# Transformer layer with gated convolution, stick-breaking attention and gated feed-forward network

A Trainium2 kernel in Tile, and a series of changes to it. Each change is traced through the code, then its result is given.

The kernel processes 2,048 positions in four groups of 512: the input projection writes queries, keys and value differences to DRAM tiles, a 31-tap causal convolution runs on the vector engine, and attention reads the stored parts back per head and key chunk. Float32 operands are split into a high and a low part, so that most products are sums of float32r matmuls in PSUM banks. Attention turns scores into running products with a reversed scan, transposes them and multiplies them by the value differences. The feed-forward part works on 2-by-2 blocks with precombined sums and reuses the space of closed pools. Traced instructions are collected in a `Graph`, whose list scheduler picks an order per engine that `in_order` pins with manual edges, while data dependencies and slot waits come from the framework's own tracking.

## The inputs

The reference program's inputs, by name, type and shape:

~~~text
x: float32 [1, 2048, 1024]
g_pre_mix: float32 [1, 1024]
w_in: float32 [1, 1024, 2560]
conv_w: float32 [1, 31, 1, 512]
conv_b: float32 [1, 512]
conv_ln_g: float32 [1, 512]
conv_ln_b: float32 [1, 512]
attn_norm_g: float32 [1, 8, 64]
w_out: float32 [1, 1024, 1024]
g_post_mix: float32 [1, 1024]
g_pre_ffn: float32 [1, 1024]
w_gate: float32 [1, 1024, 2816]
w_up: float32 [1, 1024, 2816]
w_down: float32 [1, 2816, 1024]
g_post_ffn: float32 [1, 1024]
~~~

## The kernel

This version passes the check below. Parts that the changes do not touch are left out, as marked.

~~~python
from contextlib import ExitStack
import heapq
from itertools import cycle
import concourse.bass as bass
import concourse.tile as tile
from concourse import mybir
from concourse.masks import make_identity
from concourse._compat import with_exitstack
F32 = mybir.dt.float32
F32R = mybir.dt.float32r
BF16 = mybir.dt.bfloat16
AF = mybir.ActivationFunctionType
ALU = mybir.AluOpType
AX = mybir.AxisListType
PSUM = bass.MemoryType.PSUM
DRAM = bass.MemoryType.DRAM
P = 128
S = 2048
D = 1024
KT = D // P
CH = 512
CB = CH // P
NH = 8
DH = 64
FF = 2816
NF = FF // P
G = 512
NG = S // G
TT = G // P
CW = 31
PAD = CW - 1
EPS = 1e-6
NOM = 8
PLAN = (
# ... lines 35 to 62 left out
ATTN = ((46, 0.0), (850, 1.0))
TAPS = ((30, 0.0), (130, 0.168), (170, 0.25), (280, 0.418), (320, 0.5), (460, 0.668), (500, 0.75), (800, 0.918), (860, 1.0))
SUMS = ((330, 0.0), (900, 1.0))
def at(line, pos):
    for (x0, y0), (x1, y1) in zip(line, line[1:]):
        if pos < x1:
            return y0 + (y1 - y0) * max(pos - x0, 0) / (x1 - x0)
    return line[-1][1]
LAG = 4
TAPLAG = 8
FOLD = 3
BACK = 5
class Side:
    def __init__(self, gen, scale=1.0, makes=()):
        self.gen = gen
        self.makes = set(makes)
        self.scale = scale
        self.pos = 0.0
        self.wait = None
        self.over = False
    def step(self):
        if self.over or (self.wait is not None and not self.wait()):
            return False
# ... lines 86 to 96 left out
    def reach(self, pos):
        while self.pos < pos and self.step():
            pass
# ... lines 100 to 112 left out
RATE, ISSUE, AHEAD, LAND = 350.0, 450.0, 700.0, 5000.0
LINK = {("DVE", "PE"): 57, ("PE", "Activation"): 70, ("Activation", "DVE"): 33, ("Activation", "PE"): 54,
# ... lines 115 to 117 left out
HOP = 60.0
FLIGHT = 8
ROUNDS = 12
OVER = (("attn", "late"), ("mixed", "ffnt"), ("psum", "fpsum"))
def size_of(dt):
    return 2 if "bfloat16" in str(dt) else 4
def place(a):
    s = str(getattr(a.bass_ap.tensor, "space", DRAM)).split(".")[-1]
    return bass.MemoryType.PSUM if s == bass.MemoryType.PSUM else "SB" if s in ("SB", bass.MemoryType.SB) else bass.MemoryType.DRAM
def width(a):
    n = 1
    for _, c in a.ap[1:]:
        n *= int(c)
    return n
def box(a):
    t = a.bass_ap.tensor
    size = size_of(a.dtype)
    dims = [(int(s), int(n)) for s, n in a.ap]
    row = size_of(t.dtype)
    for n in list(t.shape)[1:]:
        row *= int(n)
    p0, f0 = divmod(int(a.bass_ap.offset), row // size)
    cur = [(f0, f0 + 1)]
    for s, n in sorted((d for d in dims[1:] if d[1] > 1), key=lambda d: abs(d[0])):
        step = abs(s)
        w = cur[-1][1] - cur[0][0]
        back = s * (n - 1) if s < 0 else 0
        low = [(x + back, y + back) for x, y in cur]
        if step <= w * 2 and len(cur) == 1 or n * len(cur) > 16:
            cur = [(low[0][0], low[-1][1] + step * (n - 1))]
        else:
            cur = [(x + step * k, y + step * k) for k in range(n) for x, y in low]
    return p0, p0 + dims[0][1], [(x * size, y * size) for x, y in cur]
def meet(a, b):
    return a[0] < b[1] and b[0] < a[1] and any(x < w and y < z for x, z in a[2] for y, w in b[2])
def holds(a, b):
    return (len(a[2]) == 1 and a[0] <= b[0] and b[1] <= a[1]
            and all(a[2][0][0] <= x and y <= a[2][0][1] for x, y in b[2]))
def cost(i, kind, eng, ins, outs):
    n = width(outs[0])
    if kind == "InstMatmult":
        if size_of(ins[0].dtype) == 4 and not str(ins[0].dtype).endswith("r"):
            return 109, 270
        b = max(width(ins[0]) * 0.443, 109)
        return b, b + 165
    src = [place(a) for a in ins]
    if eng == "Activation":
        b = n * 0.833 + (49 if src[0] == bass.MemoryType.PSUM else 94) + (93 if len(ins) > 1 else 0)
        return b, b + 115
    if eng == "DVE":
        if kind == "InstTensorScalarPtr":
            if i.is_tensor_tensor_scan:
                b = 2.04 * n + 140
            elif i.is_scalar_tensor_tensor:
                b = 1.04 * n + 125
            else:
                b = 1.04 * n + 160 if place(outs[0]) == bass.MemoryType.PSUM else 0.73 * n + 113
        elif kind == "InstBNStatsAggregate":
            b = 93
        elif kind in ("InstTensorReduce", "InstBNStats"):
# ... lines 178 to 189 left out
    return b, b + 65
def in_sbuf(eng, ins, outs):
    return eng == "Pool" or width(outs[0]) >= 128 and all(place(a) == "SB" for a in ins + outs)
class Op:
    def __init__(self, n, ins, eng, dma, busy, late, size, wide):
        self.n, self.ins, self.eng, self.dma, self.wide = n, ins, eng, dma, wide
        self.busy, self.late, self.size = busy, late, size
        self.after, self.behind, self.tiles = set(), set(), set()
class Graph:
# ... lines 199 to 244 left out
    def pool(self, x):
        return self.root[x].tag.split("_")[-2]
    def roots(self, x):
        us = set(self.users[x])
        return [n for n in self.users[x] if not (self.ops[n].after | self.ops[n].behind) & us]
# ... lines 250 to 265 left out
    def forward(self, ops, prio, slots=True):
# ... lines 267 to 293 left out
        def wake(tag):
            if free[tag] and nxt[tag] < len(self.order[tag]):
                for m in parked.pop(self.order[tag][nxt[tag]], ()):
                    heapq.heappush(ready[ops[m].eng], (prio[m], m))
                    look.add(ops[m].eng)
        def grant(o):
            want = {}
            for x in o.tiles:
                if x not in slot:
                    want.setdefault(self.root[x].tag, []).append(x)
            for tag in sorted(want):
                xs = want[tag] = sorted(want[tag], key=turn.get)
                if len(free[tag]) < len(xs) or self.order[tag][nxt[tag]] != xs[0]:
                    parked.setdefault(xs[0], []).append(o.n)
                    return False
            for tag, xs in want.items():
                for x in xs:
                    _, slot[x], came[x] = heapq.heappop(free[tag])
                nxt[tag] += len(xs)
                wake(tag)
            return True
        while ev:
            t = ev[0][0]
            while ev and ev[0][0] <= t + 1e-9:
# ... lines 318 to 324 left out
                if kind == 3:
                    for x in sorted(ops[n].tiles):
# ... lines 327 to 331 left out
                        wake(tag)
                        if nxt[tag] == len(self.order[tag]):
                            for _, k, _ in free[tag]:
                                for up in over.pop((tag, k), ()):
                                    lacks[up] -= 1
                                    if not lacks[up] and up[0] in free:
                                        heapq.heappush(free[up[0]], (t, up[1], None))
                                        wake(up[0])
            while look:
                e = min(look)
                look.remove(e)
                if busy[e] > t + 1e-9:
                    continue
                held = []
                while ready[e]:
                    n = heapq.heappop(ready[e])[1]
                    o = ops[n]
                    if o.dma and len(flight) >= FLIGHT and stop[flight[-FLIGHT]] + HOP > t:
                        held.append((prio[n], n))
                        if len(held) == 1:
                            heapq.heappush(ev, (stop[flight[-FLIGHT]] + HOP, 1, n, ()))
                        if e == "SP":
                            break
                        continue
                    if o.wide and port > t + 1:
                        held.append((prio[n], n))
                        heapq.heappush(ev, (port, 1, n, ()))
                        continue
                    if slots and not grant(o):
                        continue
                    start[n], busy[e] = t, t + o.busy
                    if o.dma:
                        flight.append(n)
                        moved = max(t + AHEAD, moved) + o.size / RATE
                        stop[n] = moved + LAND
                    else:
                        if o.wide:
                            port = busy[e]
                        stop[n] = t + o.late
                    heapq.heappush(ev, (busy[e], 1, n, tuple(iss[n])))
                    for lag, then in fin[n].items():
                        heapq.heappush(ev, (stop[n] + lag, 2, n, tuple(then)))
                    if slots:
                        heapq.heappush(ev, (stop[n] + HOP, 3, n, ()))
                    break
                for h in held:
                    heapq.heappush(ready[e], h)
        assert None not in start
        return start, stop, came
    def backward(self, start, stop, came):
        N = len(self.ops)
        rev = [Op(N - 1 - o.n, None, o.eng, o.dma, o.busy, o.late, o.size, o.wide) for o in self.ops]
        for o in self.ops:
            for p in o.after:
# ... lines 386 to 396 left out
        return [-end[N - 1 - n] for n in range(N)]
    def arrange(self):
        best = last = self.forward(self.ops, range(len(self.ops)))
        for _ in range(ROUNDS):
            last = self.forward(self.ops, self.backward(*last))
            if max(last[1]) < max(best[1]):
                best = last
        self.start = best[0]
ONLY = mybir.DependencyInfo(mybir.DependencyClass.NoSync, mybir.DependencyReason.SCHED_ONLY)
HELD = mybir.DependencyInfo(mybir.DependencyClass.Sync, mybir.DependencyReason.ANTI)
def in_order(tc, g, later):
    prev = {}
    for o in sorted(g.ops, key=lambda o: g.start[o.n]):
        if o.eng in prev:
            tc.add_manual_dep(o.ins, prev[o.eng].ins.name, ONLY)
# ... lines 412 to 419 left out
    for i in later:
        for a in i.outs:
# ... lines 422 to 424 left out
            for e, m in ends[t.tag].items():
                tc.add_manual_dep(i, g.ops[m].ins.name, ONLY if e == str(i.engine).split(".")[-1] else HELD)
@with_exitstack
def layer_kernel(ctx: ExitStack, tc: tile.TileContext, x, xT, g_pre_mix, w_in, conv_w, conv_b, ln_g, ln_b,
                 attn_g, w_out, g_post_mix, g_pre_ffn, w_gate, w_up, w_down, g_post_ffn, out):
    nc = tc.nc
    cp = ctx.enter_context(tc.tile_pool(name="consts", bufs=1))
    dp = ctx.enter_context(tc.tile_pool(name="scratch", bufs=1, space=DRAM))
    cc = ctx.enter_context(tc.tile_pool(name="mixconsts", bufs=1))
    sp = ctx.enter_context(tc.tile_pool(name="small", bufs=2))
    wp = ctx.enter_context(tc.tile_pool(name="weights", bufs=2))
    rp = ctx.enter_context(tc.tile_pool(name="rows", bufs=3))
    mm = ctx.enter_context(tc.tile_pool(name="mm", bufs=2, space=PSUM))
    idr = cp.tile([P, P], F32R, name="idr")
    id32 = idr.bitcast(F32)
    nhalf = cp.tile([P, 8], F32, name="nhalf")
    nc.gpsimd.memset(nhalf, -0.5)
    rstd1 = cp.tile([P, S // P], F32, name="rstd1")
    rstd2 = cp.tile([P, S // P], F32, name="rstd2")
    hd = [dp.tile([P, D], F32, name=f"hd{t}") for t in range(S // P)]
    waiting = []
    def const(pool, name, src, shape):
        t = pool.tile(shape, F32, name=name)
        waiting.append((t, src))
        return t
    def load_consts(n):
        for t, src in waiting[:n]:
            nc.sync.dma_start(t, src)
        del waiting[:n]
    gpm = const(cp, "gpm", g_pre_mix, [P, KT])
    def bank(name):
        return mm.tile([P, G], F32, tag="mm", name=name)
    def ev(name, dt=F32, n=G):
        return rp.tile([P, n], dt, tag="ev", name=name, bufs=4)
    def row(name):
        return rp.tile([P, D], F32, tag="row", name=name, bufs=4)
    def gain(src):
        t = rp.tile([P, D], F32, tag="gain", name="gain", bufs=1)
        nc.sync.dma_start(t, src.partition_broadcast(P))
        return t
    def rstd_of(dst, ss, n, tag="ms", bufs=4):
        w = dst.shape[-1]
        m = sp.tile([P, 8], F32, tag=tag, name=tag, bufs=bufs)
        nc.gpsimd.tensor_scalar(m[:, 0:w], ss, 1.0 / n, EPS, ALU.mult, ALU.add)
        nc.gpsimd.tensor_tensor(dst, m[:, 0:w], nhalf[:, 0:w], ALU.pow)
    def rms_of(dst, src, junk=None):
        ss = sp.tile([P, 1], F32, tag="ss", name="ss", bufs=4)
        nc.scalar.activation(ev("junk", BF16, D) if junk is None else junk, src, AF.Square, accum_out=ss)
        rstd_of(dst, ss, D)
    kept = {}
    def load_w(w):
        src, n = w
        H = wp.tile([P, D], F32R, tag="wH", name="wH", bufs=3)
        L = wp.tile([P, D], F32R, tag="wL", name="wL", bufs=3)
        key = id(src), n
        raw = wp.tile([P, D], F32, tag="raw", name="raw")
# ... lines 481 to 486 left out
        kept[key] = dp.tile([P, D], F32, name=f"wL_{len(kept)}")
        nc.sync.dma_start(kept[key], L.bitcast(F32))
        return H, L
    def half_w(w):
        src, n = w
        r = wp.tile([P, D], F32, tag="raw", name="raw")
        H = wp.tile([P, D], F32R, tag="wH", name="wH", bufs=3)
        L = wp.tile([P, D], F32R, tag="wL", name="wL", bufs=3)
# ... lines 495 to 499 left out
        def __init__(self, srcs, ahead=2, load=load_w):
            self.srcs = list(srcs)
            self.load = load
            self.tiles = []
            self.n = 0
            self.ahead = ahead
        def next(self):
            while len(self.tiles) < min(self.n + 1 + self.ahead, len(self.srcs)):
                self.tiles.append(self.load(self.srcs[len(self.tiles)]))
            self.n += 1
            return self.tiles[self.n - 1]
    def split(ps, H, L):
        nc.scalar.activation(H, ps, AF.Copy)
        nc.vector.tensor_tensor(L, ps, H.bitcast(F32), ALU.subtract)
# ... lines 514 to 522 left out
    def to_col(rows, k, Hs, Ls, g, banks=bank):
# ... lines 524 to 526 left out
        H = Hs[k // 4][:, k % 4, :]
# ... lines 528 to 530 left out
    A = ExitStack()
    M = ExitStack()
    edge = ctx.enter_context(tc.tile_pool(name="edge", bufs=1, side="right"))
    nc.gpsimd.memset(edge.tile([P, 56], F32, name="edge"), 0.0)
    cm = M.enter_context(tc.tile_pool(name="mixed", bufs=1, side="right"))
    xp = ctx.enter_context(tc.tile_pool(name="acts", bufs=1))
    C = ExitStack()
    fup = C.enter_context(tc.tile_pool(name="sums", bufs=1))
    vp = C.enter_context(tc.tile_pool(name="conv", bufs=1))
    ap = A.enter_context(tc.tile_pool(name="attn", bufs=2))
    pp = A.enter_context(tc.tile_pool(name="psum", bufs=2, space=PSUM))
    cw = const(cc, "cw", conv_w, [P, CB, CW])
    small4 = cc.tile([P, 4, CB], F32, name="small4")
# ... lines 544 to 546 left out
    gpf = const(cc, "gpf", g_pre_ffn, [P, KT])
    ident = ev("ident")[:, 0:P]
    make_identity(nc, ident)
    nc.vector.tensor_copy(idr, ident)
    lower = ap.tile([P, G], F32, name="lower", bufs=1)
    nc.gpsimd.memset(lower, 0.0)
    nc.gpsimd.affine_select(lower, lower, pattern=[[1, G]], compare_op=ALU.not_equal, fill=1.0, base=P + 1 - G,
                            channel_multiplier=-1)
    vlast = cc.tile([P, 48], F32, name="vlast")
    nc.gpsimd.memset(vlast, 0.0)
    one = cc.tile([P, 1], F32, name="one")
    nc.gpsimd.memset(one, 1.0)
    gl = []
    for c in range(CB):
        t = vp.tile([P, PAD + G], F32, name=f"glu{c}")
        nc.gpsimd.memset(t[:, 0:PAD], 0.0)
        gl.append(t)
    qd = {}
    kd = {}
    vd = {}
    vsd = [dp.tile([P, S + 1], F32, name=f"vs{c}") for c in range(CB)]
    for g in range(NG):
        for h in range(NH):
            qd[h, g] = dp.tile([2, DH, G], F32R, name=f"qd{h}_{g}")
            kd[h, g] = dp.tile([P, G], F32R, name=f"kd{h}_{g}")
        for p in range(CB):
            vd[p, g] = dp.tile([P, 2, G], F32R, name=f"vd{p}_{g}")
    done = set()
    class need:
        def __init__(self, *what):
            self.what = what
        def __call__(self):
            return all(w in done for w in self.what)
        def lacks(self):
            return {w[0] for w in self.what if w not in done}
    xs = {}
    rows = {}
    def scaled(T):
        r = row("xrow")
        nc.sync.dma_start(r, x[T * P:(T + 1) * P, :])
        rs = sp.tile([P, 1], F32, tag="rs", name="rs", bufs=4)
        rms_of(rs, r)
        nc.vector.tensor_scalar(r, r, rs, None, ALU.mult)
        rows[T] = r
    rbs = {}
    def stats(T):
        r = row("xrow")
        nc.sync.dma_start(r, x[T * P:(T + 1) * P, :])
        rms_of(rstd1[:, T:T + 1], r, r)
        done.add(("stats", T))
    def turned(T):
        g, kp = divmod(T, TT)
        if kp == 0:
# ... lines 600 to 604 left out
            rb = fup.tile([P, G], F32, tag="rb", name="rb")
# ... lines 606 to 613 left out
    def hscaled(T):
        assert ("h", T) in done
        r = row("hrow")
        nc.sync.dma_start(r, hd[T])
        nc.vector.tensor_scalar(r, r, rstd2[:, T:T + 1], None, ALU.mult)
        rows["h", T] = r
    def cols(rs, tiles, g, banks=bank):
        for k in range(KT):
            to_col(rs, k, *tiles, g, banks)
            yield 1
    def prep(g):
        xs[g] = xtiles()
        if g == 0:
            idle = cycle(("z", "at"))
            yield from cols([rows[t] for t in range(TT)], xs[g], gpm,
                            lambda name: pp.tile([P, G], F32, tag=next(idle), name=name))
            return
        Hs, Ls = xs[g]
        for k in range(KT):
            r = rows["x", g * TT + k // 2][:, k % 2, :]
            H = Hs[k // 4][:, k % 4, :]
# ... lines 635 to 637 left out
    def xtiles():
        Hs, Ls = [], []
        for hf in range(2):
            H = xp.tile([P, 4, G], F32R, tag="xH", name="xH", bufs=2)
            L = xp.tile([P, 4, G], F32R, tag="xL", name="xL", bufs=2)
            Hs.append(H)
            Ls.append(L)
        return Hs, Ls
    base = {"val": 0, "gate": CB, "q": 2 * CB, "k": 3 * CB, "v": 4 * CB}
    def inproj(g, order):
        Hs, Ls = xs[g]
        aH = [lambda k: Hs[k // 4][:, k % 4, :]]
        aL = [lambda k: Ls[k // 4][:, k % 4, :]]
        wts = Weights([(w_in, base[kind] + c) for kind, c in order])
        sg = None
        later = None
        for kind, c in order:
            ps = bank("inps")
            dense([ps], *wts.next(), aH, aL)
            if later is not None:
                later()
                later = None
            if kind == "gate":
                sg = ev("sg")
                nc.scalar.activation(sg, ps, AF.Sigmoid)
            elif kind == "val":
                if g > 0:
                    yield need(("taps", g - 1, c))
                    nc.gpsimd.tensor_copy(gl[c][:, 0:PAD], gl[c][:, G:G + PAD])
                nc.vector.tensor_tensor(gl[c][:, PAD:PAD + G], ps, sg, ALU.mult)
            elif kind == "v":
                vs = ev("vs")
                nc.scalar.activation(vs, ps, AF.Copy)
                nc.sync.dma_start(vsd[c][:, g * G + 1:(g + 1) * G + 1], vs)
                step = ev("step")
                nc.gpsimd.tensor_tensor(step[:, 1:G], vs[:, 0:G - 1], vs[:, 1:G], ALU.subtract)
                nc.gpsimd.tensor_tensor(step[:, 0:1], vlast[:, c:c + 1], vs[:, 0:1], ALU.subtract)
                nc.gpsimd.tensor_copy(vlast[:, c:c + 1], vs[:, G - 1:G])
                def later(c=c, vs=step):
                    pt = bank("vps").rearrange("p (t h d) -> p t h d", t=TT, h=2)
                    for t in range(TT):
                        nc.tensor.transpose(pt[:, t, :, :].rearrange("p h d -> p (h d)"), vs[:, t * P:(t + 1) * P],
                                            id32)
                    for h in range(2):
                        vt = ev("vt", F32R)
                        v4 = vt.rearrange("p (t l d) -> p t l d", t=TT, l=2)
                        split(pt[:, :, h, :], v4[:, :, 0, :], v4[:, :, 1, :])
                        nc.sync.dma_start(vd[c, g][:, h, :].bitcast(F32), vt.bitcast(F32))
                    done.add(("v", g, c))
            else:
                H = ev("qkH", F32R)
                L = ev("qkL", F32R)
                split(ps, H, L)
                for h in range(2):
                    hp = slice(h * DH, (h + 1) * DH)
                    if kind == "q":
                        dsts = (qd[2 * c + h, g][0], qd[2 * c + h, g][1])
                    else:
                        dsts = (kd[2 * c + h, g][0:DH, :], kd[2 * c + h, g][DH:P, :])
                    nc.sync.dma_start(dsts[0].bitcast(F32), H[hp, :].bitcast(F32))
                    nc.sync.dma_start(dsts[1].bitcast(F32), L[hp, :].bitcast(F32))
            if kind != "v":
                done.add((kind, g, c))
            yield 1
        if later is not None:
            later()
    conv = {}
    def taps(g):
        acc = conv[g] = vp.tile([P, CB, G], F32, tag="acc", name="acc", bufs=2)
        for c in range(CB):
            yield need(("val", g, c))
            a = pp.tile([P, G], F32, tag="cv", name="cv", bufs=1)
            nc.vector.tensor_scalar(a, gl[c][:, 0:G], cw[:, c, 0:1], cb_[:, c:c + 1], ALU.mult, ALU.add)
            yield 1
            for k in range(1, CW):
                to = acc[:, c, :] if k == CW - 1 else a
                nc.vector.scalar_tensor_tensor(to, gl[c][:, k:k + G], cw[:, c, k:k + 1], a, ALU.mult, ALU.add)
                yield 1
            done.add(("taps", g, c))
# ... lines 717 to 719 left out
    def convnorm(g, acc):
        for t in range(TT):
            ts_ = slice(t * P, (t + 1) * P)
            ps = pp.tile([P, G], F32, tag="cv", name="lps", bufs=1).rearrange("p (c t) -> p c t", c=CB)
            for c in range(CB):
# ... lines 725 to 727 left out
            st = sp.tile([P, 6], F32, tag="st", name="st")
            nc.vector.bn_stats(st, ps.rearrange("p c t -> p (c t)"))
            mv = sp.tile([P, 3], F32, tag="mv", name="mv")
            nc.vector.bn_aggr(mv[:, 0:2], st)
            rstd_of(mv[:, 2:3], mv[:, 1:2], 1, "msc", 2)
            nc.vector.tensor_scalar(y, y, mv[:, 0:1], mv[:, 2:3], ALU.subtract, ALU.mult)
            for _ in range(LAG // 2):
                yield 3
        for c in range(CB):
            ps = pp.tile([P, G], F32, tag="cv", name="cps", bufs=1)
            for t in range(TT):
                nc.tensor.transpose(ps[:, t * P:(t + 1) * P], acc[:, c, t * P:(t + 1) * P], id32)
            s = ev("silu")
            nc.scalar.activation(s, ps, AF.Sigmoid, scale=lng[:, c:c + 1], bias=lnb[:, c:c + 1])
            nc.scalar.activation(acc[:, c, :], ps, AF.Identity, scale=lng[:, c:c + 1], bias=lnb[:, c:c + 1])
# ... lines 743 to 747 left out
    def xtile():
        return [xp.tile([P, 4, G], F32R, tag=tag, name=tag, bufs=2) for tag in ("xH", "xL")]
    def mixed(g, part, tiles=xtile):
        yield need(("attn" if part else "conv", g))
        H, L = mc[g, part] = tiles()
        ms = [ma[g, p] if part else conv[g][:, p, :] for p in range(CB)]
        for k in range(CB):
            nc.scalar.activation(H[:, k, :], ms[k], AF.Copy)
            nc.vector.tensor_tensor(L[:, k, :], ms[k], H[:, k, :].bitcast(F32), ALU.subtract)
        if part:
            done.add(("mix", g))
        yield 1
    ma = {}
    def attn(g):
        heads = {}
        def begin(h):
            QH = ap.tile([P, G], F32R, tag="QH", name="QH")
            QL = ap.tile([P, G], F32R, tag="QL", name="QL")
            for i in range(2):
                hp = slice(i * DH, (i + 1) * DH)
                nc.sync.dma_start(QH[hp, :].bitcast(F32), qd[h, g][0].bitcast(F32))
                nc.sync.dma_start(QL[hp, :].bitcast(F32), qd[h, g][1].bitcast(F32))
            return dict(QH=QH, QL=QL, prev=[lower[:, 0:1]] * TT, o=None)
        def fetch(h, c):
            K = ap.tile([P, G], F32R, tag="K", name="K")
            V = ap.tile([P, G], F32R, tag="V", name="V")
            nc.sync.dma_start(K.bitcast(F32), kd[h, c].bitcast(F32))
            nc.sync.dma_start(V.bitcast(F32), vd[h // 2, c][:, h % 2, :].bitcast(F32))
            return dict(h=h, c=c, K=K, V=V, A=[])
        def scores(u, j):
            hd_ = heads[u["h"]]
            diag = u["c"] == g
            w = (j + 1) * P if diag else G
            K = u["K"]
            z = pp.tile([P, G], F32, tag="z", name="z")
            js = slice(j * P, (j + 1) * P)
            nc.tensor.matmul(z[:, 0:w], hd_["QL"][:, js], K[:, 0:w], start=True, stop=False)
            nc.tensor.matmul(z[:, 0:w], hd_["QH"][:, js], K[:, 0:w], start=False, stop=True)
            om = ap.tile([P, G], F32, tag="om", name="om", bufs=NOM)
            nc.scalar.activation(z[:, 0:w], z[:, 0:w], AF.Sigmoid, scale=-0.125)
            r, zr = (t[:, 0:w][:, ::-1] for t in (om, z))
            if diag:
                nc.vector.tensor_tensor_scan(r, lower[:, G - w:G][:, ::-1], zr, hd_["prev"][j], ALU.add, ALU.mult)
            else:
                nc.vector.tensor_tensor_scan(r, zr, one.to_broadcast([P, w]), hd_["prev"][j], ALU.mult,
                                             ALU.bypass)
            hd_["prev"][j] = om[:, 0:1]
            if w == P and g:
                hd_["prev"][j] = sp.tile([P, 1], F32, tag="pv", name="pv", bufs=2)
                nc.gpsimd.tensor_tensor(hd_["prev"][j], om[:, 0:1], lower[:, G - P - 1:G - P], ALU.add)
            u["A"].append(om)
            return w
        def values(u, b):
            hd_ = heads[u["h"]]
            diag = u["c"] == g
            if hd_["o"] is None:
                hd_["o"] = pp.tile([P, G], F32, tag="o", name="o", bufs=1)
            o = hd_["o"]
            q0 = b * P if diag else 0
            pt = pp.tile([P, G], F32, tag="at", name="at")
            for j in range(q0 // P, TT):
                nc.tensor.transpose(pt[:, j * P:(j + 1) * P], u["A"][j][:, b * P:(b + 1) * P], id32)
            TH = ap.tile([P, G], F32R, tag="TH", name="TH")
            TL = ap.tile([P, G], F32R, tag="TL", name="TL")
# ... lines 812 to 817 left out
        def fold_halves(h):
            p = h // 2
            if h % 2 == 0:
                ot = ap.tile([P, TT, 2, DH], F32, tag="ot", name="ot", bufs=1)
# ... lines 822 to 824 left out
            pf = pp.tile([P, TT, 2, DH], F32, tag="at", name="pf")
# ... lines 826 to 828 left out
            if h % 2 == 1:
                o3 = ot.rearrange("p t h d -> p (t h) d")
                sq = ap.tile([P, 2 * TT, DH], F32, tag="oT", name="sq", bufs=1)
                nc.scalar.activation(sq, o3, AF.Square)
                ss = sp.tile([P, 2, 8], F32, tag="ss8", name="ss8")
# ... lines 834 to 836 left out
        def back(h):
            p = h // 2
            ot = pair[p]
            pt = pp.tile([P, G], F32, tag="at", name="po")
            for j in range(TT):
                nc.tensor.transpose(pt[:, j * P:(j + 1) * P], ot[:, j, :, :].rearrange("p h d -> p (h d)"), id32)
            m = cm.tile([P, G], F32, tag=f"ma{p}", name="ma", bufs=2)
# ... lines 844 to 848 left out
        for n in range(len(units) + 1):
# ... lines 850 to 869 left out
            if last is not None and last["c"] == 0:
                h = last["h"]
                oT = ap.tile([P, G], F32, tag="oT", name="oT", bufs=1)
                nc.scalar.activation(oT, heads[h]["o"], AF.Copy)
                if h % 2 == 0:
                    vsh = ap.tile([P, G], F32, tag="vsh", name="vsh", bufs=1)
# ... lines 876 to 892 left out
    def outproj(g, part):
        H, L = mc[g, part]
        if not part:
            ys[g] = big()
        wts = Weights([(w_out, CB * e + 2 * part + i) for e in range(2) for i in range(2)])
        for e in range(2):
            es = slice(e * G, (e + 1) * G)
            ws = [wts.next() for _ in range(2)]
            for t in range(TT):
                us = slice(t * P, (t + 1) * P)
                ps = bank("ops")
                for k in range(CB):
                    WH, WL = (m[:, k % 2 * G:(k % 2 + 1) * G] for m in ws[k // 2])
                    nc.tensor.matmul(ps, L[:, k, us], WH, start=k == 0, stop=False)
                    nc.tensor.matmul(ps, H[:, k, us], WH, start=False, stop=False)
                    nc.tensor.matmul(ps, H[:, k, us], WL, start=False, stop=k == CB - 1)
                y = ys[g][t][:, es]
                if part:
                    nc.vector.tensor_tensor(y, ps, y, ALU.add)
                else:
                    nc.scalar.activation(y, ps, AF.Copy)
                if t % 2:
                    yield 1
        if part:
            done.add(("out", g))
    def big():
        t = [cm.tile([P, 2, D], F32, tag="big", name="big", bufs=2) for _ in range(2)]
        return [t[i // 2][:, i % 2, :] for i in range(TT)]
    gpo = []
    def residual(T):
        for _ in residual_parts(T, row("xr"), row("junk")):
            pass
    def residual_parts(T, r, junk=None, keep=False):
# ... lines 926 to 930 left out
        rs = sp.tile([P, 1], F32, tag="rs", name="rs", bufs=4)
# ... lines 932 to 946 left out
    HF = NF // 2
    add, sub, mult = ALU.add, ALU.subtract, ALU.mult
    W = (w_gate, w_up)
    def two(t):
        return t[:, 0:G], t[:, G:2 * G]
    def four(t):
        return [t[:, i, :] for i in range(4)]
    def f32(t):
        return t.bitcast(F32)
    def matmul(ps, a, b, **flags):
        return nc.tensor.matmul(ps, a, b, skip_group_check=True, **flags)
    stored = {}
    def store(t, *key):
        stored[key] = dp.tile([P, *t.shape[1:]], F32, name="_".join(str(k) for k in key))
        nc.sync.dma_start(stored[key], t)
    def part(t, k, n, *key):
        if key not in stored:
            stored[key] = dp.tile([P, n, G], F32, name="_".join(str(k) for k in key))
        nc.sync.dma_start(stored[key][:, k, :], t)
# ... lines 966 to 973 left out
    def c11(g):
        Hs, Ls = fx[g]
        t = cm.tile([P, 2, D], F32, tag="big", name="c11", bufs=2)
# ... lines 977 to 991 left out
    def sums_split(HL, k, t, eng=nc.gpsimd):
        H, L = (m[:, k, :] for m in HL)
        nc.scalar.activation(H, t, AF.Copy)
        eng.tensor_tensor(L, t, f32(H), sub)
    def sum_in(g, n, H, L, eng=nc.vector):
        for k in range(4):
            t = ev("sumin")
            nc.sync.dma_start(t, stored["B", g, n][:, k, :])
            sums_split((H, L), k, t, eng)
    def p4(g):
        Hs, Ls = ([xp.tile([P, 4, G], F32R, tag=tag, name=tag, bufs=2)] for tag in ("xH", "xL"))
        sum_in(g, 4, Hs[0], Ls[0])
        wts = Weights([(w, j + HF) for j in range(HF) for w in W], load=half_w)
        for j in range(HF):
            for i in range(2):
                WH, WL = wts.next()
# ... lines 1008 to 1016 left out
    def sums():
        def piece(w, j, e):
            t = fup.tile([P, G], F32, tag="sum", name="sum", bufs=3)
            nc.sync.dma_start(t, w[j][:, e * G:(e + 1) * G])
            return t
        late = []
        def combine(c, a, b, op, *key):
            nc.gpsimd.tensor_tensor(c, a, b, op)
            late.append((c, *key))
# ... lines 1026 to 1049 left out
        def turn(k, name):
            ps = banks(name)
            for t in range(TT):
                nc.tensor.transpose(ps[:, t * P:(t + 1) * P], rows["h", (g + 1) * TT + t][:, k * P:(k + 1) * P], id32)
            return ps
        def piece(k, i):
            t = ev("piece")
            nc.sync.dma_start(t, stored["fx", g, k, i])
            return t
        def halves(n, t):
            if n == 4 and t4:
                sums_split(t4, k, t)
            else:
                part(t, k, TT, "B", g, n)
# ... lines 1064 to 1085 left out
    def tprep(T):
        g, k = divmod(T, TT)
        if k == 0:
            t = cm.tile([P, 2, D], F32, tag="big", name="tmp", bufs=2)
# ... lines 1090 to 1095 left out
    def chain(gens):
        for gen in gens:
            yield from gen
# ... lines 1099 to 1106 left out
    def each(fn):
        def gen(g):
            for t in range(TT):
                fn(g * TT + t)
                yield 1
        return gen
# ... lines 1113 to 1117 left out
    for name, g, cost, *mid in PLAN:
# ... lines 1119 to 1124 left out
        def due(n):
            while todo and n >= todo[0][0]:
                _, _, f_, q = todo.pop(0)
                f_(q)
# ... lines 1129 to 1139 left out
        due(1e9)
    while any([sd.step() for sd, _ in sides]):
        pass
    assert all(sd.over for sd, _ in sides)
    A.close()
    with ExitStack() as E:
        ep = E.enter_context(tc.tile_pool(name="late", bufs=1, reuse_waits="tile"))
        fb = E.enter_context(tc.tile_pool(name="fpsum", bufs=6, space=PSUM, reuse_waits="tile"))
        def gu(name):
            return fb.tile([P, G], F32, tag="gu", name=name)
        def operand(*slots, dt=F32R):
            return [pool.tile([P, 4, G], dt, tag=tag, name=f"{tag}_", bufs=2 if pool is xp else 1)
                    for pool, tag in slots]
# ... lines 1153 to 1157 left out
            pass
        for _ in outproj(NG - 1, 1):
            pass
        acc3, more = (vp.tile([P, CB, G], F32, tag="acc", name="accf", bufs=2) for _ in range(2))
        acc, more = four(acc3), four(more)
        sums3, us = acc3[:, 0:3, :], acc[0:3]
        free = [t[:, 0:G] for t in gl] + more[0:2] + [acc[3]]
        free += [fup.tile([P, G], F32, tag="rb", name="rbf")]
        free += [fup.tile([P, G], F32, tag="sum", name="sumf", bufs=3) for _ in range(3)]
        free += more[2:4]
        s1_, u_ = cycle(free[0:2]), cycle(free[3:6])
        gs = cycle(free[6:12])
        def product(ps, n, A, B, start):
            (AH, AL), (BH, BL) = A[n], B[n]
            for k in range(4):
                kc = slice(k * P, (k + 1) * P)
                for a, b, first, last in ((AL, BH, k == 0, False), (AH, BH, False, False), (AH, BL, False, k == 3)):
                    matmul(ps, a[:, kc], b[:, k, :], start=start and first, stop=last)
        def operands(g, slots, eng=nc.vector):
            for n, sl in slots:
                B[g][n] = operand(*sl)
                sum_in(g, n, *B[g][n], eng)
        def weights(g, i, j, A):
            ra = row("a22")
            A["c11"] = ra[:, G:2 * G]
            if ("p4", g, i, j) in stored:
# ... lines 1184 to 1188 left out
            for ns in ((6, 7), (5, 3)):
                r = wp.tile([P, D], F32, tag="raw", name="raw") if ns[0] == 6 else row("raw2")
# ... lines 1191 to 1193 left out
            if "p4" not in A:
                H, L = A[4] = two(rp.tile([P, D], F32R, tag="row", name="a22h", bufs=4))
                nc.scalar.activation(H, ra[:, 0:G], AF.Copy)
                A["L"] = lambda H=H, L=L: dve(L, ra[:, 0:G], f32(H), sub)
            for r, ns in raws:
                H = wp.tile([P, D], F32R, tag="wH", name="wH", bufs=3)
                L = wp.tile([P, D], F32R, tag="wL", name="wL", bufs=3)
# ... lines 1201 to 1204 left out
                yield
        u = {}
        def dve(*args):
            return nc.vector.tensor_tensor(*args).ins
        def result(i, at, c):
            if i:
                return lambda: dve(u[at], c, u[at], mult)
            u[at] = next(gs)
            nc.scalar.activation(u[at], c, AF.Silu)
            return lambda: None
        def hidden(g, j):
# ... lines 1216 to 1219 left out
            for n, t in ((1, a11), (4, a22)):
                late.append([1, t, "u", g, n, j])
            yield
            dve(a21, a21, a11, sub)
            dve(s4, a12, s2, sub)
            for n, t in ((7, a21), (2, a12)):
                late.append([1, t, "u", g, n, j])
            late.append([1, sums3, "u3", g, j])
            yield
        late = []
        def flush(n):
            for e in late:
                e[0] -= 1
            while n and late and late[0][0] < 0:
                store(*late.pop(0)[1:])
                n -= 1
        blocks = [(g, i, j) for g in (0, NG - 2) for j in range(HF) for i in range(2)]
        B = {0: {}, NG - 2: {}}
        def five(early, todo):
            NB = len(blocks)
            class Block:
# ... lines 1241 to 1250 left out
                def mul(self, ps, n, start):
                    product(ps, n, self.A, B[self.g], start)
                    flush(2)
                def first(self):
                    self.b2 = gu("b2")
                    self.mul(self.b2, 6, True)
                def second(self):
                    self.u2 = next(u_)
                    self.sum = dve(self.u2, self.b2, self.s1, add)
                def split(self):
                    if "L" in self.A:
                        self.A["L"]()
# ... lines 1263 to 1265 left out
            b.split()
            b.first()
            b.second()
            operands(0, [(3, e[0:2])])
            behind = []
            more_h = []
            for n in range(NB):
                b3 = gu("b3")
                b7 = gu("b7")
                b.mul(b7, 7, True)
                nxt = Block(n + 1) if n + 1 < NB else None
                for fn, *args in behind:
                    fn(*args)
                c11 = result(b.i, (1, 1), b.c11)
                b.mul(b3, 5, True)
                u3 = next(u_)
                dve(u3, b7, b.u2, add)
# ... lines 1283 to 1288 left out
                if nxt:
                    next(nxt.ahead)
                    nxt.first()
                for fn, *args in early.get(n, ()):
                    fn(*args)
                c11()
                c22 = result(b.i, (2, 2), u3)
# ... lines 1296 to 1324 left out
        R = []
        last = NG - 2
        def down_sums():
            wd = cycle([p for _ in range(2) for t in operand(*x2, dt=F32) for p in four(t)])
            def piece(j, e, c):
                t = next(wd)
                nc.sync.dma_start(t, w_down[j][:, c * G:(c + 1) * G])
                return t
            def pinned(*args):
                nc.gpsimd.tensor_tensor(*args)
            def get(j):
                return piece(j, 0, 1), piece(j, 0, 0), piece(j + HF, 0, 1), piece(j + HF, 0, 0)
# ... lines 1337 to 1354 left out
        def steps():
# ... lines 1356 to 1361 left out
            t = rp.tile([P, D], F32, tag="gain", name="tmp", bufs=1)
# ... lines 1363 to 1367 left out
            R.append(ctx.enter_context(tc.tile_pool(name="ffnt", bufs=1, side="right", reuse_waits="tile")))
# ... lines 1369 to 1388 left out
        def fetch(g, n, j):
            w, t = next(wr), next(ur)
            plain = {1: (j, 0), 2: (j + HF, 0), 3: (j + HF, 1)}
            if n in plain:
                f, c = plain[n]
                nc.sync.dma_start(w, w_down[f][:, c * G:(c + 1) * G])
            else:
                nc.sync.dma_start(w, stored["wd", j, n])
            nc.sync.dma_start(t, stored["u3", g, j][:, (5, 6, 3).index(n), :] if n in (5, 6, 3) else stored["u", g, n, j])
            WH, WL, UH, UL = (next(r) for r in (wHr, wLr, uHr, uLr))
            nc.scalar.activation(WH, w, AF.Copy)
            nc.gpsimd.tensor_tensor(WL, w, f32(WH), sub)
            nc.scalar.activation(UH, t, AF.Copy)
            nc.vector.tensor_tensor(UL, t, f32(UH), sub)
            return WH, WL, UH, UL
        ss = {}
        def squares(T, c, t, eng=nc.gpsimd):
            g, q = T // (2 * TT), T % (2 * TT)
            if g not in ss:
                ss[g] = sp.tile([P, 2, 8], F32, tag="ss8", name="ss")
            nc.scalar.activation(junk, t, AF.Square, scale=D ** -0.5, accum_out=ss[g][:, c, q:q + 1])
            eng.tensor_tensor(t, t, gm[:, c * G:(c + 1) * G], mult)
        def scale_of(T, c):
            if c:
                return scales.pop(T)
            ms = sp.tile([P, 1], F32, tag="msa", name="msf", bufs=4)
            g, q = T // (2 * TT), T % (2 * TT)
            nc.gpsimd.tensor_scalar(ms, ss[g][:, 0, q:q + 1], ss[g][:, 1, q:q + 1], EPS, add, add)
            rs = sp.tile([P, 1], F32, tag="rs", name="rs", bufs=4)
# ... lines 1418 to 1421 left out
        def finish(T, r, t, c):
            rs = scale_of(T, c)
            cs_ = slice(c * G, (c + 1) * G)
            nc.vector.scalar_tensor_tensor(r[:, cs_], t, rs, r[:, cs_], mult, add)
        def put(T, r):
            nc.sync.dma_start(out[T * P:(T + 1) * P, :], r)
        def rest(T, r, cs):
            return [(finish, T, r, t, c) for c, t in enumerate(cs)] + [(put, T, r)]
        LASTJ = 3
# ... lines 1431 to 1436 left out
        def slot(i, t, ps):
            g, n, j = slots[i]
            WH, WL, UH, UL = got[i]
# ... lines 1440 to 1443 left out
        for i, (g, n, j) in enumerate(slots):
            TA, TB = g * TT, (g + 1) * TT
# ... lines 1446 to 1498 left out
    def cols(w):
        w = w.reshape(KT, P, -1, P)
        return np.ascontiguousarray(w.transpose(2, 1, 0, 3)).reshape(-1, P, D)
    def halves(w):
        w = w.reshape(CB, 2, P, 2, G)
        return np.ascontiguousarray(w.transpose(3, 0, 2, 1, 4)).reshape(-1, P, D)
    def part(v):
        return np.ascontiguousarray(v.reshape(-1, P).T)
# ... lines 1507 to 1524 left out
def kernel(**inputs):
# ... lines 1526 to 1532 left out
    for name, a in _layout(inputs):
        a = _np.ascontiguousarray(a)
        arrays[f"in_{name}_dram"] = a
        args.append(nc.dram_tensor(f"in_{name}_dram", a.shape, _mybir.dt.from_np(a.dtype), kind="ExternalInput").ap())
    args.append(nc.dram_tensor("out_0_dram", (S, D), _mybir.dt.float32, kind="ExternalOutput").ap())
# ... lines 1538 to 1542 left out
~~~

## The check

Each version is built for the chip and then run in the instruction-level simulator with its race detector on. The run must end, and the outputs must be finite and agree with the reference within bounds. A version can fail by a data race (a PSUM bank conflict among them), a semaphore race, a deadlock, NaN or inf, wrong values, a read of memory that it has not written, or a refusal by the build. The simulator fills memory that was never written with NaN and refuses most reads of bytes that still belong to an earlier tile. Tile gives a tile its slot at its first write; tiles of one tag take their slots in the order in which the code first writes them, while other ready work may be reordered; a deadlock over slots is found when the kernel is built.

## Change 1, to the kernel above

~~~diff
--- before.py
+++ after.py
@@ -566,10 +566,9 @@
     vd = {}
     vsd = [dp.tile([P, S + 1], F32, name=f"vs{c}") for c in range(CB)]
     for g in range(NG):
-        for h in range(NH):
-            qd[h, g] = dp.tile([2, DH, G], F32R, name=f"qd{h}_{g}")
-            kd[h, g] = dp.tile([P, G], F32R, name=f"kd{h}_{g}")
         for p in range(CB):
+            qd[p, g] = dp.tile([P, 2, G], F32R, name=f"qd{p}_{g}")
+            kd[p, g] = dp.tile([P, 2, G], F32R, name=f"kd{p}_{g}")
             vd[p, g] = dp.tile([P, 2, G], F32R, name=f"vd{p}_{g}")
     done = set()
     class need:
@@ -688,14 +687,9 @@
                 H = ev("qkH", F32R)
                 L = ev("qkL", F32R)
                 split(ps, H, L)
-                for h in range(2):
-                    hp = slice(h * DH, (h + 1) * DH)
-                    if kind == "q":
-                        dsts = (qd[2 * c + h, g][0], qd[2 * c + h, g][1])
-                    else:
-                        dsts = (kd[2 * c + h, g][0:DH, :], kd[2 * c + h, g][DH:P, :])
-                    nc.sync.dma_start(dsts[0].bitcast(F32), H[hp, :].bitcast(F32))
-                    nc.sync.dma_start(dsts[1].bitcast(F32), L[hp, :].bitcast(F32))
+                to = (qd if kind == "q" else kd)[c, g]
+                for a, t in enumerate((H, L)):
+                    nc.sync.dma_start(to[:, a, :].bitcast(F32), t.bitcast(F32))
             if kind != "v":
                 done.add((kind, g, c))
             yield 1
@@ -761,17 +755,16 @@
     def attn(g):
         heads = {}
         def begin(h):
-            QH = ap.tile([P, G], F32R, tag="QH", name="QH")
-            QL = ap.tile([P, G], F32R, tag="QL", name="QL")
+            Q = ap.tile([P, 2, G], F32R, tag="Q", name="Q")
+            half = qd[h // 2, g][h % 2 * DH:(h % 2 + 1) * DH]
             for i in range(2):
-                hp = slice(i * DH, (i + 1) * DH)
-                nc.sync.dma_start(QH[hp, :].bitcast(F32), qd[h, g][0].bitcast(F32))
-                nc.sync.dma_start(QL[hp, :].bitcast(F32), qd[h, g][1].bitcast(F32))
-            return dict(QH=QH, QL=QL, prev=[lower[:, 0:1]] * TT, o=None)
+                nc.sync.dma_start(Q[slice(i, P, 2), :, :].bitcast(F32), half.bitcast(F32))
+            return dict(Q=Q, prev=[lower[:, 0:1]] * TT, o=None)
         def fetch(h, c):
             K = ap.tile([P, G], F32R, tag="K", name="K")
             V = ap.tile([P, G], F32R, tag="V", name="V")
-            nc.sync.dma_start(K.bitcast(F32), kd[h, c].bitcast(F32))
+            half = kd[h // 2, c][h % 2 * DH:(h % 2 + 1) * DH].rearrange("p a t -> (p a) t")
+            nc.sync.dma_start(K.bitcast(F32), half.bitcast(F32))
             nc.sync.dma_start(V.bitcast(F32), vd[h // 2, c][:, h % 2, :].bitcast(F32))
             return dict(h=h, c=c, K=K, V=V, A=[])
         def scores(u, j):
@@ -781,8 +774,8 @@
             K = u["K"]
             z = pp.tile([P, G], F32, tag="z", name="z")
             js = slice(j * P, (j + 1) * P)
-            nc.tensor.matmul(z[:, 0:w], hd_["QL"][:, js], K[:, 0:w], start=True, stop=False)
-            nc.tensor.matmul(z[:, 0:w], hd_["QH"][:, js], K[:, 0:w], start=False, stop=True)
+            nc.tensor.matmul(z[:, 0:w], hd_["Q"][:, 1, js], K[:, 0:w], start=True, stop=False)
+            nc.tensor.matmul(z[:, 0:w], hd_["Q"][:, 0, js], K[:, 0:w], start=False, stop=True)
             om = ap.tile([P, G], F32, tag="om", name="om", bufs=NOM)
             nc.scalar.activation(z[:, 0:w], z[:, 0:w], AF.Sigmoid, scale=-0.125)
             r, zr = (t[:, 0:w][:, ::-1] for t in (om, z))
~~~

The change stores queries and keys per head pair with both halves in one DRAM tile, and loads them into a single `Q` on alternate partitions and a `K` whose rows interleave the halves. Two things are to be checked: whether each partition of `Q` and `K` holds the same head dimension, and whether `box` covers the bytes of the stepped `Q` slices and the rearranged `kd` reads.

`Q[slice(i, P, 2), :, :]` puts query row d on partitions 2d and 2d + 1. `"p a t -> (p a) t"` puts key row d there too, `H` on 2d and `L` on 2d + 1. Both operands hold dimension d, so the first place is right.

For a `Q` load `box` returns partitions i to i + 64. That is too few, yet each matmul reads 0 to 128 and meets both loads. The `kd` read has 4,096-byte rows and a first dimension of 128 entries, 512 elements apart. `box` takes the 128 as partitions and only the last dimension as bytes: 0 to 2,048. The `H` store covers bytes 0 to 2,048, the `L` store 2,048 to 4,096, so `meet` gives no edge from the `L` store to the load.

In the `Graph` that store has no reader, so it can rank behind the attention chain, and nothing keeps `arrange` from starting the load first on SP. `in_order` then makes the `L` store follow the load, while the framework's own read-after-write tracking makes the load follow the `L` store. Each waits for the other.

Verdict: it deadlocks.

Result: the version deadlocked.

~~~text
DeadlockException: Deadlock detected!
  line 1531, in kernel: with _tile.TileContext(nc, schedule_with_timeline_sim=True) as tc:
~~~

## Change 2, to the kernel above

~~~diff
--- before.py
+++ after.py
@@ -137,6 +137,10 @@
     for n in list(t.shape)[1:]:
         row *= int(n)
     p0, f0 = divmod(int(a.bass_ap.offset), row // size)
+    step, rows = dims[0]
+    if step * size % row:
+        return p0, p0 + -(-step * size * rows // row) + (f0 > 0), [(0, row)]
+    rows = (rows - 1) * (step * size // row) + 1
     cur = [(f0, f0 + 1)]
     for s, n in sorted((d for d in dims[1:] if d[1] > 1), key=lambda d: abs(d[0])):
         step = abs(s)
@@ -147,7 +151,7 @@
             cur = [(low[0][0], low[-1][1] + step * (n - 1))]
         else:
             cur = [(x + step * k, y + step * k) for k in range(n) for x, y in low]
-    return p0, p0 + dims[0][1], [(x * size, y * size) for x, y in cur]
+    return p0, p0 + rows, [(x * size, y * size) for x, y in cur]
 def meet(a, b):
     return a[0] < b[1] and b[0] < a[1] and any(x < w and y < z for x, z in a[2] for y, w in b[2])
 def holds(a, b):
@@ -566,10 +570,9 @@
     vd = {}
     vsd = [dp.tile([P, S + 1], F32, name=f"vs{c}") for c in range(CB)]
     for g in range(NG):
-        for h in range(NH):
-            qd[h, g] = dp.tile([2, DH, G], F32R, name=f"qd{h}_{g}")
-            kd[h, g] = dp.tile([P, G], F32R, name=f"kd{h}_{g}")
         for p in range(CB):
+            qd[p, g] = dp.tile([P, 2, G], F32R, name=f"qd{p}_{g}")
+            kd[p, g] = dp.tile([P, 2, G], F32R, name=f"kd{p}_{g}")
             vd[p, g] = dp.tile([P, 2, G], F32R, name=f"vd{p}_{g}")
     done = set()
     class need:
@@ -688,14 +691,9 @@
                 H = ev("qkH", F32R)
                 L = ev("qkL", F32R)
                 split(ps, H, L)
-                for h in range(2):
-                    hp = slice(h * DH, (h + 1) * DH)
-                    if kind == "q":
-                        dsts = (qd[2 * c + h, g][0], qd[2 * c + h, g][1])
-                    else:
-                        dsts = (kd[2 * c + h, g][0:DH, :], kd[2 * c + h, g][DH:P, :])
-                    nc.sync.dma_start(dsts[0].bitcast(F32), H[hp, :].bitcast(F32))
-                    nc.sync.dma_start(dsts[1].bitcast(F32), L[hp, :].bitcast(F32))
+                to = (qd if kind == "q" else kd)[c, g]
+                for a, t in enumerate((H, L)):
+                    nc.sync.dma_start(to[:, a, :].bitcast(F32), t.bitcast(F32))
             if kind != "v":
                 done.add((kind, g, c))
             yield 1
@@ -761,17 +759,16 @@
     def attn(g):
         heads = {}
         def begin(h):
-            QH = ap.tile([P, G], F32R, tag="QH", name="QH")
-            QL = ap.tile([P, G], F32R, tag="QL", name="QL")
+            Q = ap.tile([P, 2, G], F32R, tag="Q", name="Q")
+            half = qd[h // 2, g][h % 2 * DH:(h % 2 + 1) * DH]
             for i in range(2):
-                hp = slice(i * DH, (i + 1) * DH)
-                nc.sync.dma_start(QH[hp, :].bitcast(F32), qd[h, g][0].bitcast(F32))
-                nc.sync.dma_start(QL[hp, :].bitcast(F32), qd[h, g][1].bitcast(F32))
-            return dict(QH=QH, QL=QL, prev=[lower[:, 0:1]] * TT, o=None)
+                nc.sync.dma_start(Q[slice(i, P, 2), :, :].bitcast(F32), half.bitcast(F32))
+            return dict(Q=Q, prev=[lower[:, 0:1]] * TT, o=None)
         def fetch(h, c):
             K = ap.tile([P, G], F32R, tag="K", name="K")
             V = ap.tile([P, G], F32R, tag="V", name="V")
-            nc.sync.dma_start(K.bitcast(F32), kd[h, c].bitcast(F32))
+            half = kd[h // 2, c][h % 2 * DH:(h % 2 + 1) * DH].rearrange("p a t -> (p a) t")
+            nc.sync.dma_start(K.bitcast(F32), half.bitcast(F32))
             nc.sync.dma_start(V.bitcast(F32), vd[h // 2, c][:, h % 2, :].bitcast(F32))
             return dict(h=h, c=c, K=K, V=V, A=[])
         def scores(u, j):
@@ -781,8 +778,8 @@
             K = u["K"]
             z = pp.tile([P, G], F32, tag="z", name="z")
             js = slice(j * P, (j + 1) * P)
-            nc.tensor.matmul(z[:, 0:w], hd_["QL"][:, js], K[:, 0:w], start=True, stop=False)
-            nc.tensor.matmul(z[:, 0:w], hd_["QH"][:, js], K[:, 0:w], start=False, stop=True)
+            nc.tensor.matmul(z[:, 0:w], hd_["Q"][:, 1, js], K[:, 0:w], start=True, stop=False)
+            nc.tensor.matmul(z[:, 0:w], hd_["Q"][:, 0, js], K[:, 0:w], start=False, stop=True)
             om = ap.tile([P, G], F32, tag="om", name="om", bufs=NOM)
             nc.scalar.activation(z[:, 0:w], z[:, 0:w], AF.Sigmoid, scale=-0.125)
             r, zr = (t[:, 0:w][:, ::-1] for t in (om, z))
~~~

The change stores queries and keys per head pair, loads `Q` on alternate partitions and `K` with interleaved halves, and extends `box` to account for the step of the first dimension. Two things are to be checked: whether the regions `box` returns let `meet` and `holds` keep every true dependency, and whether each partition of `Q` and `K` holds the same head dimension.

In the `kd` read the first dimension steps 512 elements, 2,048 bytes, against a row of 4,096. The remainder is not zero, so `box` returns p0 to p0 + 64 with bytes 0 to 4,096, since 2,048 × 128 / 4,096 = 64. `meet` then sees both the `H` store at bytes 0 to 2,048 and the `L` store at 2,048 to 4,096. A `Q` load steps two rows, so `rows` is 63 × 2 + 1 = 127 and the boxes are 0 to 127 and 1 to 128. Every matmul box, 0 to 128, meets both. `holds` is false between the two loads in either direction, so neither counts as overwriting the other.

`slice(i, P, 2)` writes query row d to partitions 2d and 2d + 1. The page "DMA: Bandwidth & Descriptors" of the Trainium skill says an SBUF-side DMA access takes its partition from dim 0, and the step of two is in dim 0. `(p a)` puts key row d at 2d for `H` and 2d + 1 for `L`. All 128 partitions pair equal dimensions, and the two matmuls add all four products.

Verdict: it passes the check.

Result: the version passed the check.

## Change 3, on top of change 2

~~~diff
--- before.py
+++ after.py
@@ -762,7 +762,7 @@
             Q = ap.tile([P, 2, G], F32R, tag="Q", name="Q")
             half = qd[h // 2, g][h % 2 * DH:(h % 2 + 1) * DH]
             for i in range(2):
-                nc.sync.dma_start(Q[slice(i, P, 2), :, :].bitcast(F32), half.bitcast(F32))
+                nc.sync.dma_start(Q[slice(i * DH, (i + 1) * DH), :, :].bitcast(F32), half.bitcast(F32))
             return dict(Q=Q, prev=[lower[:, 0:1]] * TT, o=None)
         def fetch(h, c):
             K = ap.tile([P, G], F32R, tag="K", name="K")
~~~

The change makes the two loads in `begin` write the query half to partitions 0 to 63 and 64 to 127 of `Q` instead of to alternate partitions. Two things are to be checked: whether the two loads together write all of `Q` before `scores` reads it, and whether each partition of `Q` holds the same head dimension as that partition of `K` as `fetch` loads it.

`half` is 64 rows of `[2, G]`. With i = 0 the load writes `Q[0:64]`, with i = 1 `Q[64:128]`, each over both 512-column halves. Together they write 128 partitions of 4,096 bytes. `box` gives 0 to 64 and 64 to 128, and each matmul in `scores` reads 0 to 128, so both loads are ordered before it. Nothing unwritten is read, and the first place holds.

Partition r of `Q` now holds head dimension r mod 64. `fetch` still loads `K` through `rearrange("p a t -> (p a) t")`, which puts dimension d on partitions 2d and 2d + 1, so partition r of `K` holds r // 2. The two agree only where r mod 64 equals r // 2, which is r = 0 and r = 127. On the other 126 partitions `nc.tensor.matmul` multiplies different dimensions: partition 1 pairs query dimension 1 with key dimension 0, and partition 64 pairs query dimension 0 with key dimension 32.

The sums in `z` are finite but are not the scores. The sigmoid and the scan turn them into wrong products in `om`, and the attention output is wrong for every head.

Verdict: it gives wrong values.

Result: the version gave wrong values.

~~~text
output 0 (1, 2048, 1024): relative error 4.113e-01 (under 2e-2 is asked for); farthest at (0, 1031, 29): -1.0413103103637695 for 3.9015772342681885
~~~
